# A change to a kernel

A Trainium2 kernel in raw Bass. Each change is traced through the code before it is run; then its result is given, and at the end why.

## The inputs

From the reference program:

~~~python
D_MODEL = 1024
BATCH = 1
SEQ = 256
DEPTH = 1
DEC_BATCH = 1
DEC_SEQ = 1024
PAST_LEN = 128
GRID_W = 64
NA_HEADS = 8
NA_HEAD_DIM = 64
NA_WIDTH = NA_HEADS * NA_HEAD_DIM
NA_KH_MAX = 8
NA_KW = 16
HG_HEADS = 4
HG_HEAD_DIM = 128
HG_WIDTH = HG_HEADS * HG_HEAD_DIM
HG_CHUNK = 64
N_EXPERTS = 16
EC_FACTOR = 2
D_FF = 2 * D_MODEL
IN_WIDTH = 3 * NA_WIDTH + 5 * HG_WIDTH + 2 * D_MODEL
ALPHA = (2 * DEPTH) ** 0.25
BETA = (8 * DEPTH) ** -0.25
LN_EPS = 1e-5
RMS_EPS = 1e-6
NEG_BIG = -1e30
F_MIN = 1e-30
kernel_name = 'hybrid_na_hgrn2_ec_encoder'
_drawn_inputs = setup_inputs
def setup_inputs(seed: int = 0) -> dict:
    key = jax.random.key(seed)
    ks = jax.random.split(key, 21)
    nrm = lambda k, shape, s: jax.random.normal(k, shape, jnp.float32) * s
    return {
        'x_prompt': nrm(ks[0], (BATCH, SEQ, D_MODEL), 1.0),
        'x_sample': nrm(ks[1], (DEC_BATCH, DEC_SEQ, D_MODEL), 1.0),
        'ln_in_g': 1.0 + nrm(ks[2], (D_MODEL,), 0.02),
        'ln_in_b': nrm(ks[3], (D_MODEL,), 0.02),
        'w_in': nrm(ks[4], (DEPTH, D_MODEL, IN_WIDTH), D_MODEL ** -0.5),
        'na_rpb': nrm(ks[5], (DEPTH, NA_HEADS, 2 * NA_KH_MAX - 1, 2 * NA_KW - 1), 0.1),
        'hg_lb_fwd': nrm(ks[6], (DEPTH, HG_WIDTH), 0.1),
        'hg_lb_bwd': nrm(ks[7], (DEPTH, HG_WIDTH), 0.1),
        'hg_norm_g': 1.0 + nrm(ks[8], (DEPTH, HG_WIDTH), 0.02),
        'w_branch_na': nrm(ks[9], (DEPTH, NA_WIDTH, D_MODEL), NA_WIDTH ** -0.5),
        'w_branch_hg': nrm(ks[10], (DEPTH, HG_WIDTH, D_MODEL), HG_WIDTH ** -0.5),
        'w_out': nrm(ks[11], (DEPTH, D_MODEL, D_MODEL), BETA * D_MODEL ** -0.5),
        'ln1_g': 1.0 + nrm(ks[12], (DEPTH, D_MODEL), 0.02),
        'ln1_b': nrm(ks[13], (DEPTH, D_MODEL), 0.02),
        'w_router': nrm(ks[14], (DEPTH, D_MODEL, N_EXPERTS), D_MODEL ** -0.5),
        'w_gate_e': nrm(ks[15], (DEPTH, N_EXPERTS, D_MODEL, D_FF), D_MODEL ** -0.5),
        'w_up_e': nrm(ks[16], (DEPTH, N_EXPERTS, D_MODEL, D_FF), D_MODEL ** -0.5),
        'w_down_e': nrm(ks[17], (DEPTH, N_EXPERTS, D_FF, D_MODEL), BETA * D_FF ** -0.5),
        'ln2_g': 1.0 + nrm(ks[18], (DEPTH, D_MODEL), 0.02),
        'ln2_b': nrm(ks[19], (DEPTH, D_MODEL), 0.02),
    }
def setup_inputs(seed=0):
    import zlib
    import numpy as np
    out = dict(_drawn_inputs(seed))
    spreads = {}
    factors = {'ln_in_b': 2.685,
     'na_rpb': 8.0,
     'hg_norm_g': 8.0,
     'ln1_g': 2.685,
     'ln2_g': 8.401,
     'ln2_b': 8.245,
     'ln1_b': 3.423}
    for name, (base, spread) in spreads.items():
        noise = np.random.default_rng([zlib.crc32(name.encode()), seed]).standard_normal(out[name].shape)
        drawn = base * np.exp(spread * noise) if base else spread * noise
        out[name] = __import__('jax').numpy.asarray(drawn.astype(out[name].dtype))
    for name, factor in factors.items():
        out[name] = (out[name] * factor).astype(out[name].dtype)
    return out
~~~

## The kernel

This version passes the check below. Parts that the changes do not touch are left out, as marked.

~~~python
import math
from contextlib import ExitStack
import concourse.bass as bass
from concourse import mybir
F32 = mybir.dt.float32
F32R = mybir.dt.float32r
I32 = mybir.dt.int32
U32 = mybir.dt.uint32
U8 = mybir.dt.uint8
ACT = mybir.ActivationFunctionType
ALU = mybir.AluOpType
AX = mybir.AxisListType
P = 128
D = 1024
KD = D // P
SEQS = ((0, 256), (256, 1024))
T = 1280
NT = T // P
GRID_W = 64
NA_HEADS, NA_DIM = 8, 64
KH, KW = 8, 16
HG_HEADS = 4
NAW = NA_HEADS * NA_DIM
HGW = HG_HEADS * P
IN_W = 3 * NAW + 5 * HGW + 2 * D
COL_Q, COL_K, COL_V = 0, NAW, 2 * NAW
COL_HQ, COL_ZF, COL_ZB, COL_I, COL_G = (3 * NAW + n * HGW for n in range(5))
COL_GATE = 3 * NAW + 5 * HGW
NE = 16
CAPS = (2 * 256 // NE, 2 * 1024 // NE)
TOK = CAPS[0] + CAPS[1]
# ... lines 32 to 37 left out
SLAB = 512
# ... lines 39 to 48 left out
class Stage:
# ... lines 50 to 53 left out
    def sb(self, name, shape, dt=F32):
        return self.ctx.enter_context(self.nc.sbuf_tensor(f"{self.name}_{name}", shape, dt))
    def ps(self, name, shape, dt=F32):
        return self.ctx.enter_context(self.nc.psum_tensor(f"{self.name}_{name}", shape, dt))
    def sem(self, name):
        self.semaphores.append(self.nc.alloc_semaphore(f"{self.name}_{name}"))
        return self.semaphores[-1]
    def sems(self, name, n):
        return [self.sem(f"{name}{i}") for i in range(n)]
# ... lines 63 to 68 left out
def in_steps(eng, parts):
# ... lines 70 to 74 left out
    first = (last + 1) // 2
# ... lines 76 to 84 left out
def stage_consts(nc, ident):
    with ExitStack() as ctx:
        s = Stage(nc, ctx, "const")
        zeroed, made = s.sem("zeroed"), s.sem("made")
        with nc.Block() as block:
            @block.gpsimd
            def _(pool):
                nc.gpsimd.memset(ident[:], 0.0).then_inc(zeroed, 1)
# ... lines 93 to 96 left out
ORDER = (2, 6, 7, 3, 4, 0, 1, 5)
TURNED = (3, 4, 5)
HALVED = (0, 1)
LATER = (8, 9, 10, 11)
TOKENS = ((0, 512), (512, 512), (1024, 256))
def stage_front(nc, ident, x, g, b, xln, w_in, h, hT, qk, xs, ws, xT_hi, xT_lo, room, carry,
                bias_on_pool, load_pair):
    NB, XB = 4, 3
# ... lines 105 to 111 left out
    N = len(units)
    first = [next(i for i, unit in enumerate(units) if unit[0] == j) for j in range(len(ORDER))] + [N]
# ... lines 114 to 120 left out
    with ExitStack() as ctx:
# ... lines 122 to 134 left out
        g_ready, b_ready, half_made = (s.sem(n) for n in ("g_ready", "b_ready", "half_made"))
        measured, var_ready, var_eps, rstd_ready, centred, y_ready, y_turned, x_hi, x_lo = (s.sem(n) for n in (
            "measured", "var_ready", "var_eps", "rstd_ready", "centred", "y_ready", "y_turned", "x_hi", "x_lo"))
        x_ready, y_stored, xs_stored = s.sems("x_ready", XB), s.sems("y_stored", 2), s.sem("xs_stored")
        w_ready, w_hi_done, w_lo_done = s.sems("w_ready", 2), s.sem("w_hi_done"), s.sem("w_lo_done")
        late_ready, late_hi, late_lo, late_stored = (s.sem(n) for n in (
            "late_ready", "late_hi", "late_lo", "late_stored"))
        mm_done, copied, stored = s.sem("mm_done"), s.sems("copied", NB), s.sems("stored", NB)
# ... lines 143 to 154 left out
        with nc.Block() as block:
            @block.sync
            def _(sp):
# ... lines 158 to 174 left out
                def load_late(n):
                    if n >= 1:
                        sp.wait_ge(late_lo, n)
                    at = LATER[n // KD] * SLAB
                    sp.dma_start(late[:], w_in[n % KD * P:(n % KD + 1) * P, at:at + SLAB]).then_inc(late_ready, 16)
                def store_late(n):
                    sp.wait_ge(late_lo, n + 1)
                    sp.dma_start(ws[n // KD, n % KD], late_split[:].bitcast(F32)).then_inc(late_stored, 16)
                def store(i):
                    j, t, turned = units[i]
                    for m in range(slot[i], slot[i + 1]):
                        n = m % NB
                        sp.wait_ge(copied[n], m // NB + 1)
                        if split[i]:
                            c, a, count = turned
                            sp.dma_start(qk[ORDER[j], m - slot[i], c * P:(c + 1) * P, a:a + count], out[:, n, 0:count])\
                              .then_inc(stored[n], 16)
                        elif turned:
                            c, a, count = turned
                            at = (ORDER[j] - TURNED[0]) * SLAB + c * P
                            sp.dma_start(hT[at:at + P, a:a + count], out[:, n, 0:count]).then_inc(stored[n], 16)
                        else:
                            sp.dma_start(h[rows(t), ORDER[j] * SLAB:(ORDER[j] + 1) * SLAB], out[:, n, :])\
                              .then_inc(stored[n], 16)
# ... lines 199 to 214 left out
                for i in range(NT - 2, N):
# ... lines 216 to 227 left out
                    if i == pair_at:
                        sp.wait_ge(mm_done, first[-2])
                        for m in range(slot[first[-2]] - NB, slot[first[-2]]):
                            sp.wait_ge(stored[m % NB], 16 * (m // NB + 1))
# ... lines 232 to 234 left out
                for n in range(NB):
                    sp.wait_ge(stored[n], 16 * len(range(n, slot[N], NB)))
# ... lines 237 to 256 left out
            def _(pe):
# ... lines 258 to 265 left out
                def product(i):
# ... lines 267 to 273 left out
                    for k in range(KD):
# ... lines 275 to 282 left out
                        else:
# ... lines 284 to 286 left out
                            last = nc.tensor.matmul(to, xT_lo[:, k, rows(t)], hi, start=False, stop=(k == KD - 1))
# ... lines 288 to 293 left out
                for i in range(NT, N):
                    product(i)
            @block.scalar
            def _(act):
                def weight_hi(j, v):
                    if j >= 2 and v == 0:
                        act.wait_ge(mm_done, first[j - 1])
# ... lines 301 to 313 left out
                def evict(i):
# ... lines 315 to 317 left out
                    if m >= NB:
                        act.wait_ge(stored[n], 16 * (m // NB))
# ... lines 320 to 337 left out
                for i in range(NT, N):
# ... lines 339 to 346 left out
            def _(dve):
# ... lines 348 to 383 left out
                def evict(i):
# ... lines 385 to 390 left out
                    if m >= NB:
                        dve.wait_ge(stored[n], 16 * (m // NB))
# ... lines 393 to 418 left out
                for i in range(NT, N):
# ... lines 420 to 427 left out
KRING = 11
SLOTS = 5
def attention_items():
    items = []
    for first, tokens in SEQS:
        rows = tokens // GRID_W
        kh = min(KH, rows)
        for r0 in range(0, rows, 2):
            s0, s1 = (min(max(r - kh // 2, 0), rows - kh) for r in (r0, r0 + 1))
            assert s0 % 2 == 0 and s1 - s0 in (0, 1)
            items.append(((first + r0 * GRID_W) // P, (first + s0 * GRID_W) // P,
                          (kh + s1 - s0) * GRID_W, s0 - r0 + 6, s1 != s0))
    return items
def bias_tables(nc, rpb, padded, sb, table, sems):
    zeroed, read, written, loaded, masked = sems
    W = 2 * GRID_W - 1
    per = 2 * KH - 1
    n_rows = NA_HEADS * per
    def on_pool(pool, wait_turn):
# ... lines 447 to 451 left out
        def load(head):
            pool.wait_ge(written, 16 * head + 16)
            for half in range(2):
# ... lines 455 to 457 left out
                pool.dma_start(table[half * GRID_W:(half + 1) * GRID_W, head], src).then_inc(loaded, 16)
# ... lines 459 to 464 left out
        for head in range(NA_HEADS):
            spread(head)
            load(head)
        pool.wait_ge(loaded, 16 * 2 * NA_HEADS)
        w = GRID_W - KW
        n = 0
        for half in range(2):
            rows = table[half * GRID_W:(half + 1) * GRID_W].rearrange("p h n c -> p (h n) c")
            nc.gpsimd.affine_select(out=rows[:, :, 0:w], in_=rows[:, :, 0:w], compare_op=ALU.is_ge, fill=-NEG_BIG,
                                    base=KW // 2, pattern=[[0, NA_HEADS * NROW], [1, w]],
# ... lines 475 to 477 left out
            nc.gpsimd.affine_select(out=rows[:, :, KW:], in_=rows[:, :, KW:], compare_op=ALU.is_gt, fill=-NEG_BIG,
                                    base=KW // 2 - KW, pattern=[[0, NA_HEADS * NROW], [-1, w]],
# ... lines 480 to 483 left out
def load_heads_of(sp, qk, hp, q, k_hi, k_lo, done):
    for u in range(2):
        head = slice((2 * hp + u) * NA_DIM, (2 * hp + u + 1) * NA_DIM)
        for half in range(2):
            part = slice(half * NA_DIM, (half + 1) * NA_DIM)
# ... lines 489 to 495 stand in the diff
    G = len(items)
    MAXK = (KH + 1) * GRID_W
    SLOTS, PSLOTS = 6, 4
    BANK = 512
    PAIRS = N // 2
    assert NA_DIM * 2 == P
    assert all(row == 2 and keys == MAXK for *_, keys, row, two in items if two)
    two_first = next(n for n in range(N) if items[n][-1])
    with ExitStack() as ctx:
        s = Stage(nc, ctx, "na")
        q, k_hi, k_lo = ([pair[n], s.sb(name, [P, 2, T], F32R)] for n, name in enumerate(("q", "k_hi", "k_lo")))
        v = s.sb("v", [P, 2, NT, P])
        inner = s.sb("inner", [P, 4, KH + 1, GRID_W])
        sc = s.sb("sc", [P, SLOTS, 5 * P])
        pT = s.sb("pT", [P, PSLOTS, 5 * P])
        out = s.sb("out", [P, 2, T])
        nmax, total, inv = (s.sb(name, [P, SLOTS]) for name in ("nmax", "total", "inv"))
# ... lines 513 to 519 stand in the diff
        def turned_at(g):
            n = -(-items[g][5] // P)
            return 0 if g % 2 == 0 else 3 * BANK - n * P
        with nc.Block() as block:
            @block.sync
            def _(sp):
                def load_qk(hp):
                    w = hp % 2
                    load_heads_of(sp, qk, hp, q[w], k_hi[w], k_lo[w], loaded[w])
                def load_v(hp):
                    sp.dma_start(v[:, hp % 2], h[:, COL_V + hp * P:COL_V + (hp + 1) * P]
                                 .rearrange("(t p) c -> p t c", p=P)).then_inc(v_in[hp % 2], 16)
                load_v(0)
                load_qk(1)
                load_v(1)
                for hp in range(2, NA_HEADS // 2):
                    sp.wait_ge(pv_done, (hp - 1) * PAIRS)
# ... lines 537 to 542 stand in the diff
                    pool.wait_ge(o_copied, (hp + 1) * PAIRS)
                    pool.dma_start(aT[hp * P:(hp + 1) * P, :], out[:, hp % 2]).then_inc(stored[hp % 2], 16)
                for hp in range(NA_HEADS // 2):
                    heads, to = slice(2 * hp, 2 * hp + 2), slice(hp % 2 * 2, hp % 2 * 2 + 2)
                    if hp >= 2:
                        pool.wait_ge(biased, (hp - 1) * N)
                    nc.gpsimd.tensor_copy(inner[:, to], table[:, heads, 2:2 + KH + 1, :]).then_inc(inner_copied, 1)
                    pool.wait_ge(inner_copied, hp + 1)
                    nc.gpsimd.memset(inner[0:64, to, KH, :], -NEG_BIG).then_inc(inner_edges, 1)
                    pool.wait_ge(inner_edges, 2 * hp + 1)
                    nc.gpsimd.memset(inner[64:128, to, 0, :], -NEG_BIG).then_inc(inner_edges, 1)
                    pool.wait_ge(inner_edges, 2 * hp + 2)
                    if hp >= 2:
# ... lines 556 to 563 stand in the diff
                    hp, u, _, t, k0, keys, row, two = items[g]
                    w = hp % 2
                    if g == 0:
                        pe.wait_ge(pair_in, 16 * 12)
                    if g % N == 0 and hp >= 1:
                        pe.wait_ge(loaded[w], 16 * 12 * ((hp + 1) // 2))
# ... lines 570 to 579 left out
                    last.then_inc(qk_done, 1)
                def turn(g):
# ... lines 582 to 587 left out
                    first = turned_at(g)
                    order = sorted(range(n), key=lambda c: (first + c * P) // BANK == 1)
                    for c in order:
                        if (first + c * P) // BANK == 1 and g >= 1:
                            pe.wait_ge(p_copied, g)
                        last = nc.tensor.transpose(t_ps[:, first + c * P:first + (c + 1) * P],
                                                   sc[:, g % SLOTS, c * P:(c + 1) * P], ident[:])
                    last.then_inc(p_turned, 1)
                def values(i):
# ... lines 597 to 599 left out
                    if i % PAIRS == 0:
                        pe.wait_ge(v_in[w], 16 * (hp // 2 + 1))
# ... lines 602 to 619 left out
            def _(dve):
                def bias(g):
                    hp, u, _, t, k0, keys, row, two = items[g]
                    parts, n = -(-keys // BANK), g % SLOTS
                    width = keys // parts
                    dve.wait_ge(qk_done, g + 1)
                    if two and g % N == two_first:
                        dve.wait_ge(inner_edges, 2 * hp + 2)
                    if g >= SLOTS:
                        dve.wait_ge(p_turned, g - SLOTS + 1)
                    rows = inner[:, hp % 2 * 2 + u] if two else table[:, 2 * hp + u, row:row + keys // GRID_W, :]
# ... lines 631 to 634 left out
                def invert(i):
                    dve.wait_ge(exp_done, 2 * i + 2)
                    both = slice(2 * i % SLOTS, 2 * i % SLOTS + 2)
                    nc.vector.reciprocal(inv[:, both], total[:, both]).then_inc(inverted, 1)
                def norm(g):
                    keys, n = items[g][5], g % SLOTS
# ... lines 641 to 643 left out
                def copy_o(i):
                    hp, _, _, t = items[2 * i][:4]
                    dve.wait_ge(pv_done, i + 1)
                    if i % PAIRS == 0 and hp >= 2:
                        dve.wait_ge(stored[hp % 2], 16 * (hp // 2))
# ... lines 649 to 663 left out
            def _(act):
                def exp(g):
                    keys, n = items[g][5], g % SLOTS
# ... lines 667 to 669 left out
                def copy_p(g):
# ... lines 671 to 674 left out
                    cols, first = -(-keys // P) * P, turned_at(g)
                    nc.scalar.activation(pT[:, g % PSLOTS, 0:cols], t_ps[:, first:first + cols], ACT.Copy)\
                      .then_inc(p_copied, 1)
                for g in range(G + 4):
                    if g >= 4:
                        copy_p(g - 4)
                    if g < G:
                        exp(g)
LEVELS = int(math.log2(P))
# ... lines 684 to 690 stand in the diff
    NG = len(CHUNK_GROUPS)
    R = 2 + LEVELS
    NL = 1 + LEVELS
    WS = 3
    NR = 3
# ... lines 696 to 698 left out
    with ExitStack() as ctx:
        s = Stage(nc, ctx, "hg")
        k = [carry[:, 0:2 * T].rearrange("p (d t) -> p d t", d=2), s.sb("k", [P, 2, T])[:]]
        qT = [carry[:, 2 * T:3 * T], s.sb("qT", [P, T])[:]]
        v = [carry[:, 3 * T:4 * T].rearrange("p (c t) -> p c t", c=NT), s.sb("v", [P, NT, P])[:]]
        f, lf = s.sb("f", [P, 2, T]), s.sb("lf", [P, 2, T])
        E = s.sb("E", [P, 2, NT, P + 1])
        W = s.sb("W", [P, WS, 2, T])
        qi = room[:, 0:2 * T].rearrange("p (d t) -> p d t", d=2)
        kiT = room[:, 2 * T:4 * T].rearrange("p (d c t) -> p d c t", d=2, c=NT)
        decay = s.sb("decay", [P, 2, NT])
        S = s.sb("S", [P, 2, NT, P])
        A = room[:, 4 * T:5 * T]
        mask = s.sb("mask", [P, LEVELS, 4 * P], U8)
        cols_i, rows_i, xor_i = (W[:, 0, 0, n * 512:(n + 1) * 512].bitcast(I32) if n < 2 else
                                 W[:, 0, 1, 0:512].bitcast(I32) for n in range(3))
        below = W[:, 0, 1, 512:1024]
        lb, omlb = s.sb("lb", [P, 2, HG_HEADS]), s.sb("omlb", [P, 2, HG_HEADS])
        lb_e, lb_r = s.sb("lb_e", [P, 2, HG_HEADS]), s.sb("lb_r", [P, 2, HG_HEADS])
        fout = [room[:, 5 * T:5 * T + SLAB], s.sb("fout", [P, SLAB])[:]]
# ... lines 719 to 725 stand in the diff
             "lb_in", "iota_done", "q_done", "z_done", "clamped", "ln_done", "scanned",
             "dec_done", "pool_d", "dve_d", "exp_done", "w_ready", "qi_done", "ki_turned", "ki_copied", "l_mm",
             "a_done", "ds_mm", "s_made", "o_mm", "o_copied", "stored", "chain", "lb_ready"))
        fx_half = s.sem("fx_half")
        f_copied, f_stored = s.sem("f_copied"), s.sems("f_stored", 2)
# ... lines 731 to 736 left out
        points = [("first",)] * 12
# ... lines 738 to 746 left out
        def halves(view, m, side):
            return view.rearrange("p c (b h j) -> p c b h j", h=2, j=m)[:, :, :, side, :]
# ... lines 749 to 773 left out
        with nc.Block() as block:
            @block.sync
            def _(sp):
                def load_head(p):
                    w = p % 2
                    if p >= 2:
                        sp.wait_ge(w_ready, (p - 1) * R)
                        sp.wait_ge(o_mm, (p - 1) * NG)
                    rows = slice(p * P, (p + 1) * P)
                    for d in range(2):
                        sp.dma_start(k[w][:, d], hT[(d + 1) * HGW + p * P:(d + 1) * HGW + (p + 1) * P, :])\
                          .then_inc(k_in[w], 16)
                    sp.dma_start(qT[w], hT[rows, :]).then_inc(q_in[w], 16)
                    sp.dma_start(v[w], h[:, COL_I + p * P:COL_I + (p + 1) * P].rearrange("(t p) c -> p t c", p=P))\
                      .then_inc(v_in[w], 16)
                def load_block(n):
                    sp.wait_ge(fx_half, last_half(n - KRING) + 1)
                    sp.dma_start(fw[:, n % KRING].bitcast(F32), ws[n // KD, n % KD]).then_inc(fw_in[n % KRING], 16)
                def last_half(n):
                    return 2 * ((n // KD + 1) * NT - 1) + (n % KD) // 4
                def load_tile(i):
                    sp.wait_ge(fx_half, 2 * (i - 1))
                    sp.dma_start(fx[:, i % 2].bitcast(F32), xs[i % NT]).then_inc(fx_in[i % 2], 16)
                def store_unit(i):
                    sp.wait_ge(f_copied, i + 1)
                    at = LATER[i // NT] * SLAB
                    sp.dma_start(h[i % NT * P:(i % NT + 1) * P, at:at + SLAB], fout[i % 2])\
                      .then_inc(f_stored[i % 2], 16)
                def store_head(hd):
                    sp.wait_ge(o_copied, (hd + 1) * NG)
                    sp.dma_start(o[:, hd * P:(hd + 1) * P].rearrange("(t p) c -> p t c", p=P), chunked(A))\
                      .then_inc(stored, 16)
# ... lines 806 to 812 stand in the diff
                        store_head(heads_begin[i] - 1)
                        if heads_begin[i] + 1 < HG_HEADS:
                            load_head(heads_begin[i] + 1)
                        else:
                            sp.wait_ge(w_ready, (HG_HEADS - 1) * R)
                            sp.wait_ge(o_mm, (HG_HEADS - 1) * NG)
                            load_first_weights(sp)
                    new_slab = i % NT == NT - 1 and i // NT + 1 < len(LATER)
                    blocks = range(KRING + i // NT * KD, min(KRING + (i // NT + 1) * KD, KD * len(LATER)))
# ... lines 822 to 830 left out
                    if i == 2:
                        load_head(1)
                store_head(HG_HEADS - 1)
                for u in range(2):
                    sp.wait_ge(f_stored[u], 16 * (U // 2))
# ... lines 836 to 841 stand in the diff
                    pool.wait_ge(scanned, hd * 2 + min(r + 1, 2))
                    wait_slot(pool, hd, r)
                    for to, a, b in exponents(r)[:3]:
                        last = nc.gpsimd.tensor_tensor(to, a, b, ALU.subtract)
                    last.then_inc(pool_d, 1)
# ... lines 847 to 855 left out
            def _(pe):
                done = [0]
                def fill(point):
# ... lines 859 to 862 left out
                    if half == 0:
                        pe.wait_ge(fx_in[i % 2], 16 * (i // 2) + 16)
                        if i >= 2:
                            pe.wait_ge(f_copied, i - 1)
                    for c in range(4 * half, 4 * half + 4):
                        n = i // NT * KD + c
                        if i % NT == 0:
                            pe.wait_ge(fw_in[n % KRING], 16 * (n // KRING) + 16)
                        hi, lo = fw[:, n % KRING, 0], fw[:, n % KRING, 1]
                        nc.tensor.matmul(f_acc[i % 2][:], fx[:, i % 2, 0, c, :], hi, start=(c == 0), stop=False)
                        nc.tensor.matmul(f_acc[i % 2][:], fx[:, i % 2, 0, c, :], lo, start=False, stop=False)
                        last = nc.tensor.matmul(f_acc[i % 2][:], fx[:, i % 2, 1, c, :], hi, start=False,
                                                stop=(c == KD - 1))
                    last.then_inc(fx_half, 1)
                def head(hd, w):
                    def turn_keys(n):
# ... lines 879 to 886 left out
                        for c in range(count):
                            last = nc.tensor.transpose(ring[n % NR][:, c * P:(c + 1) * P],
                                                       W[:, d, 1, (a + c) * P:(a + c + 1) * P], ident[:])
# ... lines 890 to 914 left out
                    pe.wait_ge(v_in[w], 16 * (hd // 2) + 16)
# ... lines 916 to 942 left out
                for _ in range(points.count(("first",))):
                    fill(("first",))
# ... lines 945 to 947 left out
            def _(act):
# ... lines 949 to 959 left out
                def gates(p, w):
                    act.wait_ge(k_in[w], 32 * (p // 2) + 32)
# ... lines 962 to 966 left out
                    act.wait_ge(q_in[w], 16 * (p // 2) + 16)
# ... lines 968 to 1020 left out
                evict(units_until(("first",)) - 1)
                start(0)
                evict(units_until(("first",)))
# ... lines 1024 to 1026 left out
            def _(dve):
# ... lines 1028 to 1081 left out
                def head(hd, w):
# ... lines 1083 to 1101 left out
                    def gather(n):
                        for g, (a, count) in enumerate(CHUNK_GROUPS):
                            cols, width = slice(a * P, (a + count) * P), count * P
                            dve.wait_ge(l_mm, (hd * NL + n) * NG + g + 1)
                            if n == 0:
                                if hd >= 1:
                                    dve.wait_ge(stored, 16 * hd)
# ... lines 1109 to 1161 left out
SAMPLE_ROWS, PROMPT_ROW = 32 + NE, 64
AFF_ROWS, AFF_COLS = PROMPT_ROW + NE, SEQS[1][1] // 2
def aff_place(t):
    at = t * P - SEQS[1][0]
# ... lines 1166 to 1168 left out
MIX_ORDER = [*range(SEQS[0][1] // P, NT), *range(SEQS[0][1] // P)]
# ... lines 1170 to 1180 left out
def stage_mix_out(nc, ident, h, aT, o, norm_g, w_na, w_hg, w_out, xln, g, b, w_router, x1, y, affT, best, found_at,
# ... lines 1182 to 1185 left out
    with ExitStack() as ctx:
# ... lines 1187 to 1208 left out
        lg, at = small[:, 0:NE], small[0:AFF_ROWS, P:2 * P]
        s.semaphores += w_ready
        w_ready = w_ready + s.sems("w_late", BLOCKS - SLOTS)
        spare = s.sb("spare", [P, D])
        gates_in, x_ready = s.sems("gates_in", 2), s.sems("x_ready", 2)
        (w_hi_done, w_lo_done, norm_in, small_in, a_ready, o_ready, g_ready, sg_done, gg_half, gg_done, half_made,
         squared, ss_done, var_done, hstd_done, a_hi, a_lo, scaled, oh_done, oh_turned, o_hi, o_lo, open_done,
         acc_done, weighed, added, m_turned, m_hi_done, m_lo_done) = (s.sem(n) for n in (
# ... lines 1217 to 1220 left out
        (out_done, summed, measured, var_ready, var_eps, rstd_ready, centred, x1_done, y_done, x1_turned, x1_copied,
         lg_done, maxed, exp_done, inverted, aff_done, aff_turned, aff_copied, x1_stored) = (s.sem(n) for n in (
# ... lines 1223 to 1225 left out
        picked = s.sem("picked")
        y_stored, aff_cleared, affT_cleared = s.sems("y_stored", 2), s.sem("aff_cleared"), s.sem("affT_cleared")
# ... lines 1228 to 1250 left out
        def experts_of(t):
            first = aff_place(MIX_ORDER[t])[0]
# ... lines 1253 to 1273 left out
        with nc.Block() as block:
            @block.sync
            def _(sp):
# ... lines 1277 to 1280 left out
                def load_heads(t):
# ... lines 1282 to 1286 left out
                    sp.dma_start(g_in[:], h[rows(t), COL_G:COL_G + HGW]).then_inc(g_ready, 16)
                    if t >= 1:
                        sp.wait_ge(a_lo, t)
                    sp.dma_start(a_in[:], aT[:, rows(t)].rearrange("(k p) t -> p k t", p=P)).then_inc(a_ready, 16)
# ... lines 1291 to 1295 left out
                def load_x(t):
                    if t <= 1:
                        sp.wait_ge(w_lo_done, SLOTS + 4 + t + 2)
# ... lines 1299 to 1302 left out
                sp.dma_start(norm_all[:], rows_of(norm_g, HGW)).then_inc(norm_in, 16)
# ... lines 1304 to 1330 left out
            def _(pe):
# ... lines 1332 to 1337 left out
                def mix(t, x, branches=(0, 1)):
# ... lines 1339 to 1382 left out
                def turn_aff(t):
                    pe.wait_ge(aff_done, t + 1)
                    nc.tensor.transpose(at, aff[:], ident[:]).then_inc(aff_turned, 1)
# ... lines 1386 to 1549 left out
            def _(dve):
# ... lines 1551 to 1591 left out
                        nc.vector.tensor_tensor(m_lo[:, 4 * n:4 * n + 4], blocks(bank_of(("mix", t, n))[:]),
                                                m_hi[:, 4 * n:4 * n + 4].bitcast(F32), ALU.subtract)\
# ... lines 1594 to 1636 left out
                def keep(t):
# ... lines 1638 to 1641 left out
                    nc.vector.tensor_copy(affT[experts_of(t), col:col + P], at[experts_of(t), :]).then_inc(aff_copied, 1)
# ... lines 1643 to 1728 left out
COLS = D // HALVES
STRIP = D // QUADS
# ... lines 1731 to 1750 left out
def stage_choose(nc, ident, affT, best, at, gates, picks, gates4, picks4, load_first_pieces):
    CP, CS = CAPS
# ... lines 1753 to 1756 left out
    with ExitStack() as ctx:
# ... lines 1758 to 1760 left out
        pair = s.sb("pair", [SAMPLE_ROWS, 2, CS])
        taken, first = s.sb("taken", [P, 2, NE]), s.sb("first", [P, NE], U8)
        tp_p, tp_4, tp_s = s.ps("tp_p", [P, 2, NE]), s.ps("tp_4", [P, 2, NE]), s.ps("tp_s", [P, 2, SAMPLE_ROWS])
        cleared, chain, found, paired, turned, turned_p, made = (s.sem(n) for n in (
            "cleared", "chain", "found", "paired", "turned", "turned_p", "made"))
        with nc.Block() as block:
# ... lines 1767 to 1774 left out
            def _(dve):
                for n in range(EARLY_PICKS, 3 * CS // 8 - 1):
# ... lines 1777 to 1780 left out
                    pick(nc, n, affT[0:rows, :], best, at, CP).then_inc(chain, 1)
                    if r == JOINT_ROUNDS[-1] + 1 and op == 0:
                        nc.vector.tensor_copy(at_f[prompt, :], at[prompt, joint_cols]).then_inc(found, 1)
# ... lines 1784 to 1795 left out
                nc.vector.memset(pair[:], 0.0).then_inc(cleared, 1)
                dve.wait_ge(cleared, 3)
                nc.vector.tensor_copy(pair[0:NE, 0, :], best[0:NE, CP:TOK]).then_inc(paired, 1)
# ... lines 1799 to 1802 left out
                nc.vector.tensor_copy(pair[last_half, 0, :], best[last_half, back]).then_inc(paired, 1)
# ... lines 1804 to 1808 left out
                nc.vector.tensor_tensor(first[:], tp_s[:, 0, 0:NE], taken[:, 0, :], ALU.is_ge).then_inc(made, 1)
                dve.wait_ge(made, 6)
                for x in range(2):
                    nc.vector.copy_predicated(taken[:, x, :], first[:], tp_s[:, x, 0:NE]).then_inc(made, 1)
# ... lines 1813 to 1828 left out
def stage_experts(nc, ident, x1, w_gate, w_up, w_down, gates, picks, gates4, picks4, y, raw, low, w_ready, norm_g, norm_b, out):
    CP, CS = CAPS
    G = NE * PIECES
    with ExitStack() as ctx:
# ... lines 1833 to 1851 left out
        hi_done, lo_done, sample_mm, prompt_mm = (s.sem(n) for n in ("hi_done", "lo_done", "sample_mm", "prompt_mm"))
        strip_copied, joined = s.sem("strip_copied"), s.sem("joined")
        silu_done, silu_p_done, hid_done, hid_p_done = (s.sem(n) for n in ("silu_done", "silu_p_done", "hid_done", "hid_p_done"))
        hid_turned, hid_p_turned, hid_hi_done, hid_lo_done, hdn_p_done = (s.sem(n) for n in (
            "hid_turned", "hid_p_turned", "hid_hi_done", "hid_lo_done", "hdn_p_done"))
        gathered, in_turned, x_hi_done, x_lo_done, x_p_done = (s.sem(n) for n in (
            "gathered", "in_turned", "x_hi_done", "x_lo_done", "x_p_done"))
        out_read, added, at_ready = (s.sem(n) for n in ("out_read", "added", "at_ready"))
        half_made, affine_in, norm_in, norm_stored = s.sem("half_made"), s.sem("affine_in"), \
            s.sems("norm_in", NORM_BUFS), s.sems("norm_stored", NORM_BUFS)
        totalled, mean_ready, squared, var_ready, rstd_ready, centred, normed = (s.sem(n) for n in (
            "totalled", "mean_ready", "squared", "var_ready", "rstd_ready", "centred", "normed"))
        row_added, row_measured, row_mv_ready, row_var_ready, row_rstd_ready, row_centred, row_done, row_stored = (
            s.sem(n) for n in ("row_added", "row_measured", "row_mv_ready", "row_var_ready", "row_rstd_ready",
# ... lines 1866 to 1888 left out
        with nc.Block() as block:
# ... lines 1890 to 1898 left out
            def _(pool):
# ... lines 1900 to 1948 left out
                def load_rows(j, at):
                    n = (NT + 1 - j) % 2
                    u, _, x = norm_rows(j)
                    pool.indirect_dma_start(x, None, y, bass.IndirectOffsetOnAxis(at[n][:], 0)).then_inc(norm_in[u], 16)
                def store_rows(j, at):
# ... lines 1954 to 1956 left out
                    pool.indirect_dma_start(out, bass.IndirectOffsetOnAxis(at[n][:], 0), x, None).then_inc(row_stored, 16)
# ... lines 1958 to 2032 left out
            def _(pe):
# ... lines 2034 to 2137 left out
                def join_strips():
# ... lines 2139 to 2141 left out
                    for j in range(QUADS):
                        x, at = divmod(j * STRIP, COLS)
# ... lines 2144 to 2176 left out
            def _(act):
# ... lines 2178 to 2212 left out
                def copy_hidden_prompt(e, half):
# ... lines 2214 to 2216 left out
                    nc.scalar.activation(hdn_p[:, half * KD:(half + 1) * KD, :].rearrange("p k c -> p (k c)"),
                                         hidden_p_turned(half)[:, 0:KD * CP], ACT.Copy).then_inc(hdn_p_done, 1)
# ... lines 2219 to 2396 left out
def build(nc, x, ln_in_g, ln_in_b, w_in, rpb, lb_fwd, lb_bwd, norm_g, w_na, w_hg, w_out, ln1_g, ln1_b, w_router,
# ... lines 2398 to 2400 left out
    xln, h, aT, o = scratch("xln", [T, D]), scratch("h", [T, IN_W]), scratch("aT", [NAW, T]), scratch("o", [T, HGW])
    x1, y = scratch("x1", [T, D]), scratch("y", [T, D])
    qk = scratch("qk", [2, 2, NAW, T])
    hT, xs, ws = scratch("hT", [3 * HGW, T]), scratch("xs", [NT, P, 2, KD, P]), scratch("ws", [len(LATER), KD, P, 2, SLAB])
    padded = nc.dram_tensor("padded", [NA_HEADS * (2 * KH - 1), GRID_W, 2 * GRID_W - 1], F32)
    with ExitStack() as ctx:
        s = Stage(nc, ctx, "main")
        ident = s.sb("ident", [P, P])
        stage_consts(nc, ident)
        routing, mix = ctx.enter_context(ExitStack()), ctx.enter_context(ExitStack())
# ... lines 2411 to 2416 stand in the diff
            pair = [pair[:, n] for n in range(3)]
            with ExitStack() as front:
                f = Stage(nc, front, "front")
                xT_hi, xT_lo = f.sb("xT_hi", [P, KD, T], F32R), f.sb("xT_lo", [P, KD, T], F32R)
                wide = f.sb("wide", [NA_HEADS * (2 * KH - 1), 2 * GRID_W - 1])
                on_pool = bias_tables(nc, rpb, padded, wide, table, f.sems("table", 5))
                stage_front(nc, ident, x, ln_in_g, ln_in_b, xln, w_in, h, hT, qk, xs, ws, xT_hi, xT_lo,
                            table[:].rearrange("p h n c -> p (h n c)"), carry[:], on_pool,
                            lambda sp: load_heads_of(sp, qk, 0, *pair, pair_in))
            fw, fx = b.sb("fw", [P, KRING, 2, SLAB], F32R), b.sb("fx", [P, 2, 2, KD, P], F32R)
            fw_in, fx_in = b.sems("fw_in", KRING), b.sems("fx_in", 2)
            def load_filler(sp):
                for i in range(2):
# ... lines 2430 to 2440 stand in the diff
                    src = (w_na, w_hg)[n * P // NAW]
# ... lines 2442 to 2448 stand in the diff
        affT = s.sb("affT", [AFF_ROWS, AFF_COLS])
        stage_mix_out(nc, ident, h, aT, o, norm_g, w_na, w_hg, w_out, xln, ln1_g, ln1_b, w_router, x1, y, affT, best, at,
                      wroom[:].rearrange("p (n d) -> p n d", d=D), w_in_room)
        mix.close()
        with ExitStack() as experts:
            m = Stage(nc, experts, "pieces")
            with ExitStack() as shared:
                ring = [shared.enter_context(nc.sbuf_tensor(f"pieces_raw{n}", [P, PER * D], F32)) for n in range(RAW)]
            low, w_ready = [m.sb(f"low{n}", [P, PER * D], F32R) for n in range(RAW)], m.sems("w_ready", RAW)
# ... lines 2458 to 2460 left out
            stage_choose(nc, ident, affT, best, at, gates, picks, gates4, picks4, load_first_pieces)
            routing.close()
            stage_experts(nc, ident, x1, w_gate, w_up, w_down, gates, picks, gates4, picks4, y, ring, low, w_ready, ln2_g, ln2_b, out)
def kernel(**inputs):
# ... lines 2465 to 2481 left out
    args.append(nc.dram_tensor("out", [T, D], _mybir.dt.float32, kind="ExternalOutput").ap())
# ... lines 2483 to 2485 left out
~~~

## The check

Each version is built for the chip and then run in the instruction-level simulator with its race detector on. The run must end, and the outputs must be finite and agree with the reference within bounds. A version can fail by a data race, a semaphore race, a deadlock, NaN or inf, wrong values, a read of memory that it has not written, or a refusal by the build. The simulator fills memory that was never written with NaN and refuses most reads of bytes that still belong to an earlier tile.

## Change 1, to the kernel above

~~~diff
--- before.py
+++ after.py
@@ -489,7 +489,7 @@
             sp.dma_start(q[part, u, :].bitcast(F32), qk[0, half, head, :]).then_inc(done, 16)
             sp.dma_start(k_hi[part, u, :].bitcast(F32), qk[1, 0, head, :]).then_inc(done, 16)
             sp.dma_start(k_lo[part, u, :].bitcast(F32), qk[1, 1, head, :]).then_inc(done, 16)
-def stage_attention(nc, ident, h, qk, table, aT, pair, pair_in, load_filler):
+def stage_attention(nc, ident, h, qk, table, aT, pair, pair_in, stored, load_filler, load_first_head):
     items = [(hp, u, n % 2) + item for hp in range(NA_HEADS // 2) for n, (item, u) in
              enumerate((item, u) for item in attention_items() for u in range(2))]
     N = 2 * len(attention_items())
@@ -513,7 +513,7 @@
         s_ps = [s.ps(f"s{m}", [P, 2, 512]) for m in range(2)]
         t_ps = s.ps("t", [P, 3 * BANK])
         o_ps = s.ps("o", [P, BANK])
-        loaded, v_in, stored = s.sems("loaded", 2), s.sems("v_in", 2), s.sems("stored", 2)
+        loaded, v_in = s.sems("loaded", 2), s.sems("v_in", 2)
         qk_done, biased, exp_done, inverted, normed = (s.sem(n) for n in ("qk_done", "biased", "exp", "inverted", "normed"))
         p_turned, p_copied, pv_done, o_copied = (s.sem(n) for n in ("p_turned", "p_copied", "pv_done", "o_copied"))
         inner_copied, inner_edges, padded = s.sem("inner_copied"), s.sem("inner_edges"), s.sem("padded")
@@ -537,6 +537,8 @@
                     load_qk(hp)
                     load_v(hp)
                 load_filler(sp)
+                sp.wait_ge(qk_done, (NA_HEADS // 2 - 1) * N)
+                load_first_head(sp)
             @block.gpsimd
             def _(pool):
                 def store(hp):
@@ -556,8 +558,6 @@
                         store(hp - 2)
                 for hp in range(NA_HEADS // 2 - 2, NA_HEADS // 2):
                     store(hp)
-                for w in range(2):
-                    pool.wait_ge(stored[w], 16 * (NA_HEADS // 4))
             @block.tensor
             def _(pe):
                 def scores(g):
@@ -684,7 +684,7 @@
 CHUNK_GROUPS = [(a, min(4, NT - a)) for a in range(0, NT, 4)]
 LN_SPLIT = 2.0 ** -60
 def stage_recurrence(nc, ident, h, hT, xs, ws, lb_fwd, lb_bwd, o, room, carry, fw, fx, fw_in, fx_in,
-                     load_first_weights):
+                     head_in, aT_stored, load_first_weights):
     assert all(first % P == 0 and tokens % P == 0 for first, tokens in SEQS)
     starts = {first // P for first, _ in SEQS}
     ends = {(first + tokens) // P - 1 for first, tokens in SEQS}
@@ -719,7 +719,7 @@
         ring = [s.ps(f"ring{m}", [P, 512]) for m in range(NR)]
         l_ps = [s.ps(f"l{m}", [P, 512]) for m in range(NG)]
         f_acc = [s.ps(f"facc{m}", [P, SLAB]) for m in range(2)]
-        v_in, k_in, q_in = s.sems("v_in", 2), s.sems("k_in", 2), s.sems("q_in", 2)
+        k_in, q_in, v_in = ([first, s.sem(name)] for first, name in zip(head_in, ("k_in1", "q_in1", "v_in1")))
         (lb_in, iota_done, q_done, z_done, clamped, ln_done, scanned, dec_done, pool_d, dve_d,
          exp_done, w_ready, qi_done, ki_turned, ki_copied, l_mm, a_done, ds_mm, s_made, o_mm, o_copied, stored,
          chain, lb_ready) = (s.sem(n) for n in (
@@ -806,7 +806,6 @@
                 with nc.allow_non_contiguous_dma(reason="512 lower bounds, one per partition and head"):
                     for d, src in enumerate((lb_fwd, lb_bwd)):
                         sp.dma_start(lb[:, d, :], src.rearrange("(h p) -> p h", p=P)).then_inc(lb_in, 16)
-                load_head(0)
                 heads_begin = {units_until((hd - 1, "pairs", NL - 1)): hd for hd in range(1, HG_HEADS)}
                 for i in range(U):
                     if i in heads_begin:
@@ -836,6 +835,8 @@
                 sp.wait_ge(stored, 16 * HG_HEADS)
             @block.gpsimd
             def _(pool):
+                for w in range(2):
+                    pool.wait_ge(aT_stored[w], 16 * (NA_HEADS // 4))
                 nc.gpsimd.iota(cols_i, pattern=[[0, 4], [1, P]], base=0, channel_multiplier=0).then_inc(iota_done, 1)
                 nc.gpsimd.iota(rows_i, pattern=[[0, 4 * P]], base=0, channel_multiplier=1).then_inc(iota_done, 1)
                 def difference(hd, r):
@@ -2411,6 +2412,9 @@
         with ExitStack() as bias:
             b = Stage(nc, bias, "bias")
             table = b.sb("table", [P, NA_HEADS, NROW, GRID_W])
+            with ExitStack() as under:
+                under.enter_context(nc.sbuf_tensor("under_route", [P, 2 * TOK], F32, side="right"))
+                wroom = under.enter_context(nc.sbuf_tensor("wroom", [P, SLOTS * D], F32, side="right"))
             pairs = bias.enter_context(ExitStack())
             carry = pairs.enter_context(nc.sbuf_tensor("carry", [P, 2 * KD * SLAB], F32R, side="right"))
             pair, pair_in = carry[:, 0:6 * T].rearrange("p (n u t) -> p n u t", n=3, u=2), b.sem("pair_in")
@@ -2430,11 +2434,19 @@
                     sp.dma_start(fx[:, i].bitcast(F32), xs[i]).then_inc(fx_in[i], 16)
                 for n in range(KRING):
                     sp.dma_start(fw[:, n].bitcast(F32), ws[n // KD, n % KD]).then_inc(fw_in[n], 16)
-            stage_attention(nc, ident, h, qk, table, aT, pair, pair_in, load_filler)
+            head_in, aT_stored = b.sems("head_in", 3), b.sems("aT_stored", 2)
+            def load_first_head(sp):
+                k, q, v = (wroom[:, n * T:m * T] for n, m in ((0, 2), (2, 3), (3, 4)))
+                for d in range(2):
+                    sp.dma_start(k[:, d * T:(d + 1) * T], hT[(d + 1) * HGW:(d + 1) * HGW + P, :]).then_inc(head_in[0], 16)
+                sp.dma_start(q, hT[0:P, :]).then_inc(head_in[1], 16)
+                sp.dma_start(v.rearrange("p (c t) -> p c t", c=NT), h[:, COL_I:COL_I + P].rearrange("(t p) c -> p t c", p=P))\
+                  .then_inc(head_in[2], 16)
+            stage_attention(nc, ident, h, qk, table, aT, pair, pair_in, aT_stored, load_filler, load_first_head)
             pairs.close()
             best, at = (routing.enter_context(nc.sbuf_tensor(f"route_{n}", [AFF_ROWS, TOK], dt, side="right"))
                         for n, dt in (("best", F32), ("at", U32)))
-            wroom = mix.enter_context(nc.sbuf_tensor("wroom", [P, SLOTS * D], F32, side="right"))
+            mix.enter_context(nc.sbuf_tensor("wroom_held", [P, SLOTS * D], F32, side="right"))
             w_in_room = [nc.alloc_semaphore(f"mo_w_ready{n}") for n in range(SLOTS)]
             def load_first_weights(sp):
                 for n in range(SLOTS):
@@ -2442,7 +2454,7 @@
                     sp.dma_start(wroom[:, n * D:(n + 1) * D], src[n * P % NAW:n * P % NAW + P, :])\
                       .then_inc(w_in_room[n], 16)
             stage_recurrence(nc, ident, h, hT, xs, ws, lb_fwd, lb_bwd, o, table[:].rearrange("p h n c -> p (h n c)"),
-                             wroom[:], fw, fx, fw_in, fx_in, load_first_weights)
+                             wroom[:], fw, fx, fw_in, fx_in, head_in, aT_stored, load_first_weights)
         gates = [s.sb(f"gates{n}", [CAPS[n], NE]) for n in range(2)]
         picks = [s.sb(f"picks{n}", [CAPS[n], NE + 1], U32) for n in range(2)]
         gates4, picks4 = s.sb("gates4", [P, NE]), s.sb("picks4", [P, NE], U32)
~~~

### Trace

1. Diff in order.
 - `stage_attention` gains the parameters `stored` and `load_first_head`.
 - The local `stored` semaphores go away.
 - SP in attention waits on `qk_done` and calls `load_first_head`.
 - Pool in attention loses its two final waits on `stored`.
 - `stage_recurrence` gains `head_in` and `aT_stored`.
 - `k_in, q_in, v_in` become pairs of one passed and one local semaphore.
 - `load_head(0)` is removed.
 - Pool in recurrence first waits on `aT_stored`.
 - `build` allocates `under_route` and `wroom` on the right and frees them before `carry`.
 - `load_first_head` is new, and `wroom_held` reserves the bytes later.

2. Where does `wroom` lie? Let E be the right end.
 - `under_route` is 2·160·4 = 1280 bytes, [E-1280, E). `wroom` is 5·1024·4 = 20480 bytes, [E-21760, E-1280).
 - `best` and `at` are 160·4 = 640 bytes each, together 1280. `wroom_held` then starts where `wroom` did, and it is allocated after `pairs.close()`.
 - 640 and 1280 are multiples of 128, so splitting one tensor into two shifts nothing at such an alignment.
 - The recurrence and `load_first_weights` use the old handle over reserved bytes. Using a handle after its context closed is already done with `ring`, whose `shared` stack closes before `ring` goes to `stage_experts`.

3. Does the early load hit live data? `carry` is 8192·4 = 32768 bytes, [E-32768, E).
 - Each `pair[n]` is 2·1280·4 = 10240 bytes: q [E-32768, E-22528), k_hi [E-22528, E-12288), k_lo [E-12288, E-2048).
 - `wroom` overlaps k_hi[0] and k_lo[0] but not q[0].
 - These serve `w = hp % 2 == 0`, so hp 0 and hp 2. Scores of hp 2 are g in [2N, 3N), and hp 3 uses the separate `s.sb` buffers.
 - SP waits `qk_done >= (NA_HEADS // 2 - 1) * N` = 3N. `last.then_inc(qk_done, 1)` sits on the final matmul of each g, and the Trainium skill's TensorE page says matmuls complete in program order. Every read of pair 0 is therefore finished.

4. Is an earlier DMA write into pair 0 still open? `load_qk(2)` makes 2·2·3 = 12 DMAs on `loaded[0]`. PE waits `16 * 12 * ((hp + 1) // 2)` = 192 before hp 2. The first pair has `pair_in` at 192. Both waits precede the qk_done value 3N that SP waits for, so write after write is ordered.

5. Can that SP wait block something? The hp 2 and hp 3 loads and the filler are issued before it, and nothing in attention waits on `head_in`. PE needs no later SP instruction to reach 3N. There is no cycle.

6. Are the contents the same as in `load_head(0)`?
 - k: `hT[(d+1)*HGW : +P]` to columns d·T, matching `carry[:, 0:2T]` viewed `p (d t)`.
 - q: `hT[0:P]` to 2T:3T.
 - v: `h[:, COL_I:COL_I+P]` to 3T:4T with the same rearrangement. 4T = 5120 floats fills `wroom` exactly.
 - The sources are slabs 3, 4, 5 (hT) and 6 (h), all in `ORDER`. Front ends with `sp.wait_ge(stored[n], ...)` over every slot, so the DRAM writes have landed.

7. Counts. `head_in[0]` gets 2·16 = 32, and ACT waits `32 * (p // 2) + 32`: 32 for p=0, then 64 for p=2 after `load_head(2)` adds 32. `head_in[1]` and `head_in[2]` get 16, then 32, against 16·(p//2)+16. The zip gives k, q, v in the order of `head_in`. Heads 1 and 3 use the new local semaphores with the old counts.
 `load_head(2)` still waits `w_ready` and `o_mm` of head 0 before overwriting.

8. Semaphore lifetime. `head_in` and `aT_stored` belong to `b`, whose stack spans both stages. The cleanup lines of `Stage` are left out, but `fw_in`, `fx_in` of the same `b` already cross the same boundary with DMAs in flight. The last increments of each are consumed inside recurrence: Pool waits 32 on each `aT_stored`, fed by two stores each (hp 0,2 and hp 1,3). `copy_o` still waits 16 for hp 2 and 3.

9. Removed waits: Pool in attention no longer waits on `stored` for the last stores of `out` to `aT`. Do recurrence tensors cover `na_out`?
 - Attention bytes from the common left base: q, k_hi, k_lo 30720; v to 40960; inner (9216) to 50176; sc (15360) to 65536; pT (10240) to 75776; out [75776, 86016).
 - Recurrence: k 10240, qT 15360, v 20480, f 30720, lf 40960, E (10320) to 51280, W about [51280, 82000), decay to about 82080, S about [82080, 92320), then mask, lb, fout.
 - So `out` lies under W slot 2 (about [71760, 82000)), decay and the start of S. A writer there must come after the stores of `out` to `aT`.

10. Who writes there first?
 - `load_head(1)` writes k, qT, v below 20480, the lb DMAs write above 92320, and f, lf and E end at 51280. All miss `out`.
 - W slot 0 ends at about 61520. The iotas land there, behind Pool's waits in any case.
 - Pool's `difference` follows the same waits on its own queue.
 - DVE's and ACT's writing lines for W slot 2, decay and S are mostly left out. Masks are made from `cols_i` and `rows_i` in W slot 0, under `iota_done`, and slot 0 has to be consumed before exponents reuse it. That puts exponents of slot 2 after iota, hence after `aT_stored`.
 - The values of decay come from the scan (`scanned`, `dec_done`). Whether DVE waits `iota_done` before it is not printed. Even otherwise, the values of decay for head 0 need gates, clamp, ln and scan first, but time orders nothing for a race detector. This is the residual risk. S needs W products through the exponent path and is ordered.

11. Does `aT` reach mix_out safely? Pool's waits in recurrence come before that block ends, and `load_heads` reads `aT` in a later block.

12. Operand legality: plain F32 DMAs from SP into SBUF with contiguous last dimensions; nothing casts. Space: the early `wroom` is freed before `carry` (21760 < 32768), so the peak does not grow. Names `wroom`, `under_route`, `wroom_held` differ.

13. Weighing. No printed line gives a fault. The riskiest new access is recurrence writing over `na_out` while the `aT` stores read it; for the exponents of W slot 2, `pool.wait_ge(aT_stored[w], 16 * (NA_HEADS // 4))` ahead of the iotas closes it; the overwrite of k_hi[0] and k_lo[0] is closed by the 3N wait. The forecast is a pass, with a data race on decay as the remaining possibility.

Verdict before the run: it passes the check (chance of passing: 84 in 100).

### Result

The version passed the check.

## Why change 1 passed

A near version read memory that it had not written, or went out of bounds:

~~~text
RuntimeError: Attempt to read data for sbuf tensor wroom (id: 38) accessed memory that's potentially conflicting with
  - carry (line 2416, 
~~~

From that version to this one:

~~~diff
--- before.py
+++ after.py
@@ -2413,4 +2413,7 @@
             b = Stage(nc, bias, "bias")
             table = b.sb("table", [P, NA_HEADS, NROW, GRID_W])
+            with ExitStack() as under:
+                under.enter_context(nc.sbuf_tensor("under_route", [P, 2 * TOK], F32, side="right"))
+                wroom = under.enter_context(nc.sbuf_tensor("wroom", [P, SLOTS * D], F32, side="right"))
             pairs = bias.enter_context(ExitStack())
             carry = pairs.enter_context(nc.sbuf_tensor("carry", [P, 2 * KD * SLAB], F32R, side="right"))
@@ -2434,6 +2437,5 @@
             head_in, aT_stored = b.sems("head_in", 3), b.sems("aT_stored", 2)
             def load_first_head(sp):
-                at = 2 * KD * SLAB - 2 * TOK - SLOTS * D
-                k, q, v = (carry[:, at + n * T:at + m * T].bitcast(F32) for n, m in ((0, 2), (2, 3), (3, 4)))
+                k, q, v = (wroom[:, n * T:m * T] for n, m in ((0, 2), (2, 3), (3, 4)))
                 for d in range(2):
                     sp.dma_start(k[:, d * T:(d + 1) * T], hT[(d + 1) * HGW:(d + 1) * HGW + P, :]).then_inc(head_in[0], 16)
@@ -2445,5 +2447,5 @@
             best, at = (routing.enter_context(nc.sbuf_tensor(f"route_{n}", [AFF_ROWS, TOK], dt, side="right"))
                         for n, dt in (("best", F32), ("at", U32)))
-            wroom = mix.enter_context(nc.sbuf_tensor("wroom", [P, SLOTS * D], F32, side="right"))
+            mix.enter_context(nc.sbuf_tensor("wroom_held", [P, SLOTS * D], F32, side="right"))
             w_in_room = [nc.alloc_semaphore(f"mo_w_ready{n}") for n in range(SLOTS)]
             def load_first_weights(sp):
~~~

The riskiest access is the early load of head 0: issued during attention, it is read in recurrence as `wroom`.

The deciding rule comes from the check and its message: in the simulator most reads of bytes must go through the tensor that last wrote them. The near version wrote through `carry[:, at + n * T:at + m * T]`. With `at` = 8192 - 320 - 5120 = 2752 floats, that starts 11008 bytes into `carry`, the very bytes of `wroom` (32768 - 21760 = 11008). Recurrence then read `wroom`, allocated only after `pairs.close()`, and the simulator stopped: reading `wroom` "accessed memory that's potentially conflicting with - carry". The address was right; the owner was not.

The passing version allocates `wroom` before `carry`, at the same place because `under_route` stands in for `best` and `at`. It writes through `wroom[:, n * T:m * T]`, so the writer and reader share one tensor, and `wroom_held` keeps later tensors off the bytes.

Order is kept by `sp.wait_ge(qk_done, (NA_HEADS // 2 - 1) * N)`: the load overlaps the low pair's `k_hi` and `k_lo`, whose last reads are scores below 3N. Pool's own later writes in recurrence follow the late `aT` stores through its `aT_stored` waits before the iotas. How the near version would fare on a chip is not run.

The trace in hindsight. The forecast was right. Steps 2 and 3 decided it: placement of `wroom`, and the 3N wait over `k_hi` and `k_lo`. The trace did not name the ownership risk that the near version's message shows; step 2 only argued that a handle may outlive its context, and never asked under which tensor the early load writes.

Step 10 rested on left-out DVE and ACT lines for W slot 2, decay and S. The clean run with the race detector settles that doubt for the simulator; the writing lines themselves stay mostly unprinted. Step 8 rested on unprinted `Stage` cleanup, which the pass likewise settles only for the simulator.

To carry over. When a load is moved ahead of the allocation its readers use, check that it writes through the same tensor the readers name, besides checking that the bytes coincide and that earlier readers of those bytes have been waited for.
